# A change to a kernel

A Trainium2 kernel in Tile. Each change is traced through the code before it is run; then its result is given, and at the end why.

## The inputs

From the reference program:

~~~python
D_MODEL = 1024
BATCH = 1
SEQ = 512
DEPTH = 2
N_MIXERS = 2
CHUNK = 64
RMS_EPS = 1e-6
RWKV_HEAD = 64
RWKV_HEADS = D_MODEL // RWKV_HEAD
DECAY_LORA = max(32, int(round(1.8 * D_MODEL ** 0.5 / 32)) * 32)
A_LORA = max(32, int(round(1.8 * D_MODEL ** 0.5 / 32)) * 32)
GATE_LORA = max(32, int(round(0.6 * D_MODEL ** 0.8 / 32)) * 32)
GN_EPS = 64e-5
N_SHIFT_MIX = 6
SGU_BLOCK = 128
D_SGU = D_MODEL
SGU_GROUPS = 8
SGU_GROUP_DIM = D_SGU // SGU_GROUPS
LN_EPS = 1e-5
D_FF = -(-8 * D_MODEL // (3 * 256)) * 256
N_A = (DEPTH + 1) // N_MIXERS + (0 if N_MIXERS == 2 else 0)
N_B = DEPTH // N_MIXERS
kernel_name = "rwkv7_sgu_interleaved_sandwich_trunk"
_drawn_inputs = setup_inputs
def setup_inputs(seed: int = 0) -> dict:
    key = jax.random.key(seed)
    ks = jax.random.split(key, 32)
    D = D_MODEL
    nrm = lambda k, shape, scale: jax.random.normal(k, shape, jnp.float32) * scale
    return {
        "x": nrm(ks[0], (BATCH, SEQ, D), 1.0),
        "norm_gains": 1.0 + nrm(ks[1], (DEPTH, 4, D), 0.1),
        "rwkv_mix": jax.random.uniform(ks[2], (N_A, N_SHIFT_MIX, D), jnp.float32),
        "rwkv_w_rkv": nrm(ks[3], (N_A, 3, D, D), D ** -0.5),
        "rwkv_w0": jax.random.uniform(ks[4], (N_A, D), jnp.float32, -6.5, -1.5),
        "rwkv_w1": nrm(ks[5], (N_A, D, DECAY_LORA), D ** -0.5),
        "rwkv_w2": nrm(ks[6], (N_A, DECAY_LORA, D), 0.5 * DECAY_LORA ** -0.5),
        "rwkv_a0": nrm(ks[7], (N_A, D), 0.1),
        "rwkv_a1": nrm(ks[8], (N_A, D, A_LORA), D ** -0.5),
        "rwkv_a2": nrm(ks[9], (N_A, A_LORA, D), 0.5 * A_LORA ** -0.5),
        "rwkv_g1": nrm(ks[10], (N_A, D, GATE_LORA), D ** -0.5),
        "rwkv_g2": nrm(ks[11], (N_A, GATE_LORA, D), GATE_LORA ** -0.5),
        "rwkv_k_k": 0.85 + nrm(ks[12], (N_A, D), 0.05),
        "rwkv_k_a": 1.0 + nrm(ks[13], (N_A, D), 0.05),
        "rwkv_r_k": -0.04 + nrm(ks[14], (N_A, RWKV_HEADS, RWKV_HEAD), 0.02),
        "rwkv_gn_w": 1.0 + nrm(ks[15], (N_A, D), 0.1),
        "rwkv_gn_b": nrm(ks[16], (N_A, D), 0.02),
        "rwkv_w_o": nrm(ks[17], (N_A, D, D), D ** -0.5),
        "sgu_w_in": nrm(ks[18], (N_B, D, 2 * D_SGU), D ** -0.5),
        "sgu_b_in": nrm(ks[19], (N_B, 2 * D_SGU), 0.02),
        "sgu_ln_w": 1.0 + nrm(ks[20], (N_B, D_SGU), 0.1),
        "sgu_ln_b": nrm(ks[21], (N_B, D_SGU), 0.02),
        "sgu_ws": nrm(ks[22], (N_B, SGU_GROUPS, SGU_BLOCK, SGU_BLOCK), SGU_BLOCK ** -0.5),
        "sgu_bs": 1.0 + nrm(ks[23], (N_B, SGU_GROUPS, SGU_BLOCK), 0.1),
        "sgu_w_out": nrm(ks[24], (N_B, D_SGU, D), D_SGU ** -0.5),
        "ffn_w_gate": nrm(ks[25], (DEPTH, D, D_FF), D ** -0.5),
        "ffn_w_up": nrm(ks[26], (DEPTH, D, D_FF), D ** -0.5),
        "ffn_w_down": nrm(ks[27], (DEPTH, D_FF, D), D_FF ** -0.5),
    }
def setup_inputs(seed=0):
    import zlib
    import numpy as np
    out = dict(_drawn_inputs(seed))
    spreads = {}
    factors = {'rwkv_w1': 3.001,
     'rwkv_w2': 2.974,
     'rwkv_gn_b': 2.967,
     'sgu_b_in': 4.129,
     'sgu_ln_b': 7.808}
    for name, (base, spread) in spreads.items():
        noise = np.random.default_rng([zlib.crc32(name.encode()), seed]).standard_normal(out[name].shape)
        drawn = base * np.exp(spread * noise) if base else spread * noise
        out[name] = __import__('jax').numpy.asarray(drawn.astype(out[name].dtype))
    for name, factor in factors.items():
        out[name] = (out[name] * factor).astype(out[name].dtype)
    return out
~~~

## The kernel

This version passes the check below. Parts that the changes do not touch are left out, as marked.

~~~python
from contextlib import ExitStack
import concourse.bass as bass
import concourse.tile as tile
from concourse import mybir
from concourse.masks import make_identity
F32 = mybir.dt.float32
F32R = mybir.dt.float32r
I32 = mybir.dt.int32
AF = mybir.ActivationFunctionType
ALU = mybir.AluOpType
P = 128
T = 512
D = 1024
KT = D // P
TT = T // P
H2 = 8
C = 64
NC = T // C
DFF = 2816
NJ = DFF // P
RMS_EPS = 1e-6
GN_EPS = 64e-5
LN_EPS = 1e-5
LN_HALF = -0.6931471805599453
BANKS_RWKV = dict(pa=(0,), pl=(1, 2), pt=(3, 4), pb=(5, 6), pe=(0, 7, 3, 4), us=(0,), yp=(7,), mp=(5,), pf=(6,),
                  h0=(1, 3, 5, 7), h1=(2, 4, 0, 6), tr=(1, 2))
BANKS = dict(pa=(3, 4, 0, 7), pb=(1, 2, 5, 6), h0=(1, 2, 5, 6), h1=(3, 4, 0, 7), tr=(1, 2, 5, 6))
SLOTS = 17
E2 = 7
PLAN = "P0 E0 P1 E1 P2 E2 P3 E3 X0 F0 B0 F1 V0 V1 V2 V3 B1 S0 F2 S1 F3 N0 B2 N1 B3 S2 N2 S3 N3".split()
XV = "xxxessss"
XSLOTS = 13
LAG = 2
DECAY = 0.5 * 0.6065306597126334
class Norm:
    def __init__(self, trunk, col):
        self.k, self.col = trunk, col
        self.hT, self.xts, self.y = [], [], []
    def step(self, tt, xt):
        k, nc = self.k, self.k.nc
        if not self.hT:
            self.hT = [k.slot([P, 2, T], F32R, "hT") for _ in range(KT)]
        self.xts.append(xt)
        tok = slice(tt * P, (tt + 1) * P)
        gain = lambda kt: k.vec[self.col][:, kt:kt + 1]
        for srcs in k.rows_T(xt, lambda n: k.bank("tr", n)):
            for kt, src in srcs:
                nc.scalar.activation(self.hT[kt][:, 0, tok], src, AF.Copy, scale=gain(kt))
            for kt, src in srcs:
                nc.vector.scalar_tensor_tensor(self.hT[kt][:, 1, tok], src, gain(kt), self.hT[kt][:, 0, tok].bitcast(F32),
                                               op0=ALU.mult, op1=ALU.subtract)
    def finish(self):
        k = self.k
        junk = k.sm.tile([P, D], F32, name="hn", tag="hn", bufs=2)
        for xt in self.xts:
            s = [k.sumsq(xt[:, c:c + 512], junk[:, c:c + 512]) for c in (0, 512)]
            y = k.sm.tile([P, 1], F32, name="y2", tag="y2", bufs=8)
            self.y.append(k.rsqrt1(s[1], k.part(s[0], 1.0 / D, RMS_EPS), 1.0 / D, y))
    def row(self):
        k, nc = self.k, self.k.nc
        t = k.sm.tile([P, D], F32, name="hn", tag="hn", bufs=2)
        yb, dg = t[:, 0:T], t[:, T:2 * T]
        pt = k.bank("tr", "yb")
        for tt in range(TT):
            nc.gpsimd.tensor_scalar(dg[:, tt * P:(tt + 1) * P], k.ident, self.y[tt][:, 0:1], None, op0=ALU.mult)
        nc.tensor.matmul(pt, k.ones, dg, start=True, stop=True)
        nc.scalar.copy(yb, pt)
        return yb
class Trunk:
    def __init__(self, ctx, tc, ins, out):
        self.ctx, self.tc, self.nc = ctx, tc, tc.nc
        self.i = ins
        self.out = out
        nc = tc.nc
        ep = ctx.enter_context
        self.const = ep(tc.tile_pool(name="const", bufs=1))
        self.wp = ep(tc.tile_pool(name="wp", bufs=2))
        self.xp = ep(tc.tile_pool(name="xp", bufs=TT))
        self.f0p = ep(tc.tile_pool(name="f0p", bufs=2))
        self.gp = ep(tc.tile_pool(name="gp", bufs=2))
        self.sm = ep(tc.tile_pool(name="sm", bufs=4))
        self.sp = ep(tc.tile_pool(name="sp", bufs=1))
        self.wx, self.nw = None, 0
        self.side = nc.vector
        self.ps = ep(tc.tile_pool(name="ps", bufs=1, space=bass.MemoryType.PSUM))
        self.tags, self.turn = BANKS_RWKV, {}
        self.ident = self.const.tile([P, P], F32, name="ident")
        make_identity(nc, self.ident)
        self.ones = self.const.tile([P, P], F32, name="ones")
        nc.gpsimd.memset(self.ones, 1.0)
        nc.scalar.activation(self.small("rr"), self.ones[:, 0:1], AF.Sqrt)
    def bank(self, tag, name):
        use = self.tags[tag]
        n = self.turn.get(use, 0)
        self.turn[use] = n + 1
        return self.ps.tile([P, 512], F32, name=name, tag=f"b{use[n % len(use)]}", bufs=1)
    def pa(self, name="pa"):
        return self.bank("pa", name)
    def pb(self, name="pb"):
        return self.bank("pb", name)
    def accs(self, half):
        return [self.bank("h1" if half else "h0", "acc") for _ in range(TT)]
    def slot(self, shape, dt, name, tag="s"):
        if tag == "x":
            return self.sx.tile(shape, dt, name=name, tag="x", bufs=XSLOTS)
        return self.sp.tile(shape, dt, name=name, tag="s", bufs=SLOTS)
    def split(self, hi, lo, src):
        self.nc.scalar.copy(hi, src)
        self.nc.vector.tensor_tensor(lo, src, hi.bitcast(F32), op=ALU.subtract)
    def weight(self, src, pool=False, spare=None):
        nc = self.nc
        shape = [P] + list(src.shape[1:])
        raw = self.wp.tile(shape, F32, name="wraw", tag="wraw", bufs=2)
        nc.sync.dma_start(out=raw, in_=src)
        self.nw += 1
        wp = self.wx if self.wx and self.nw % 2 else self.wp
        if spare:
            hi, lo = (spare(n, shape, F32R) for n in ("whi", "wlo"))
        else:
            hi = wp.tile(shape, F32R, name="whi", tag="whi", bufs=2)
            lo = wp.tile(shape, F32R, name="wlo", tag="wlo", bufs=2)
        if pool:
            nc.scalar.copy(hi, raw)
            nc.gpsimd.tensor_tensor(lo, raw, hi.bitcast(F32), op=ALU.subtract)
        else:
            self.split(hi, lo, raw)
        return hi, lo
    def mm3(self, out, lhs, rhs, start, stop):
        mm = self.nc.tensor.matmul
        mm(out, lhs[0], rhs[0], start=start, stop=False)
        mm(out, lhs[0], rhs[1], start=False, stop=False)
        mm(out, lhs[1], rhs[0], start=False, stop=stop)
    def rsqrt(self, ss, n, scale, eps):
        nc, sm = self.nc, self.sm
        v = nc.vector
        a = sm.tile([P, n], F32, name="nr_a", tag="nr_a")
        v.tensor_scalar(a, ss, scale, eps, op0=ALU.mult, op1=ALU.add)
        h = sm.tile([P, n], I32, name="nr_h", tag="nr_h")
        v.tensor_scalar(h, a.bitcast(I32), 1, None, op0=ALU.arith_shift_right)
        y = sm.tile([P, n], F32, name="nr_y", tag="nr_y")
        v.tensor_scalar(y.bitcast(I32), h, -1.0, float(0x5F3759DF), op0=ALU.mult, op1=ALU.add)
        t = sm.tile([P, n], F32, name="nr_t", tag="nr_t")
        for _ in range(3):
            v.tensor_tensor(t, y, y, op=ALU.mult)
            v.scalar_tensor_tensor(t, t, -0.5, a, op0=ALU.mult, op1=ALU.mult)
            v.scalar_tensor_tensor(y, t, 1.5, y, op0=ALU.add, op1=ALU.mult)
        return y
    def bcast_row(self, row):
        t = self.gp.tile([P, D], F32, name="gain", tag="gain", bufs=2)
        self.nc.gpsimd.dma_start(out=t, in_=row.partition_broadcast(P))
        return t
    def small(self, name):
        return self.sm.tile([P, 1], F32, name=name, tag=name, bufs=6 if name in ("rc", "rh") else 4)
    def sumsq(self, src, junk):
        s = self.small("ss")
        self.nc.scalar.activation(junk, src, AF.Square, accum_out=s)
        return s
    def part(self, s, scale, eps):
        g = self.side
        c, h = self.small("rc"), self.small("rh")
        g.tensor_scalar(c, s, scale, eps, op0=ALU.mult, op1=ALU.add)
        g.tensor_scalar(h, s, -0.5 * scale, -0.5 * eps, op0=ALU.mult, op1=ALU.add)
        return c, h
    def rsqrt1(self, s, part, scale, y=None):
        nc, v = self.nc, self.nc.vector
        c, h = part
        r, m, t = (self.small(n) for n in ("rr", "rm", "rt"))
        y = self.small("ry") if y is None else y
        nc.scalar.activation(r, s, AF.Sqrt, scale=scale, bias=c[:, 0:1])
        self.side.tensor_scalar(m, s, -0.5 * scale, h[:, 0:1], op0=ALU.mult, op1=ALU.add)
        v.reciprocal(r, r)
        v.scalar_tensor_tensor(t, r, m[:, 0:1], r, op0=ALU.mult, op1=ALU.mult)
        v.scalar_tensor_tensor(y, t, 1.5, r, op0=ALU.add, op1=ALU.mult)
        return y
    def rows_T(self, xt, bank):
        for q in range(2):
            pt = bank("ptr")
            for j in range(4):
                kt = q * 4 + j
                self.nc.tensor.transpose(pt[:, j * P:(j + 1) * P], xt[:, kt * P:(kt + 1) * P], self.ident)
            yield [(q * 4 + j, pt[:, j * P:(j + 1) * P]) for j in range(4)]
    def prenorm(self, col):
        return Norm(self, col)
    def start_x(self, xts, norm):
        for tt in range(TT):
            norm.step(tt, xts[tt])
        norm.finish()
    def out_proj(self, acts, wrows, nk, row, xts, store=None, tail=3, norm=None, spare=None):
        nc = self.nc
        v = nc.vector
        gain = self.bcast_row(row)
        nu = nk // 2
        cols = [slice(0, 512), slice(512, 1024)]
        late = (1, 1) if spare else (0, tail)
        accs, f0, part = [None, None], [], []
        def mms(half, k, tt, w):
            tok = slice(tt * P, (tt + 1) * P)
            hi, lo = acts(k)
            self.mm3(accs[half][tt], (hi[:, tok], lo[:, tok]), w, k == 0, k == nk - 1)
        def unit(half, u):
            own = spare if half and u < nu - late[1] else None
            hi, lo = self.weight(wrows(u)[:, :, cols[half]], spare=own)
            return [(2 * u + j, (hi[:, j, :], lo[:, j, :])) for j in range(2)]
        def first(half):
            accs[half] = self.accs(half)
            for u in range(nu - late[half]):
                for k, w in unit(half, u):
                    for tt in range(TT):
                        mms(half, k, tt, w)
        def post0(tt, junk):
            acc = accs[0][tt]
            s = self.sumsq(acc, junk)
            if tt % 2 == 0:
                f0.append(self.f0p.tile([P, 2, 512], F32, name="f0", tag="f0", bufs=2))
            v.tensor_tensor(f0[-1][:, tt % 2, :], acc, gain[:, cols[0]], op=ALU.mult)
            part.append(self.part(s, 1.0 / D, RMS_EPS))
            if tt == (0 if spare else TT - 1):
                nc.scalar.activation(junk[:, 0:1], part[tt][0], AF.Sqrt)
        def post1(tt, hn):
            acc, lo, hi = accs[1][tt], hn[:, 0:512], hn[:, 512:1024]
            s = self.sumsq(acc, lo)
            v.tensor_tensor(hi, acc, gain[:, cols[1]], op=ALU.mult)
            y = self.rsqrt1(s, part[tt], 1.0 / D)
            for f, c in ((f0[tt // 2][:, tt % 2, :], cols[0]), (hi, cols[1])):
                v.scalar_tensor_tensor(xts[tt][:, c], f, y[:, 0:1], xts[tt][:, c], op0=ALU.mult, op1=ALU.add)
                if store is not None and tt == TT - 1:
                    nc.sync.dma_start(out=store[tt * P:(tt + 1) * P, c], in_=xts[tt][:, c])
            if store is not None and tt < TT - 1:
                nc.sync.dma_start(out=store[tt * P:(tt + 1) * P, :], in_=xts[tt])
        hn_tile = lambda: self.sm.tile([P, D], F32, name="hn", tag="hn", bufs=2)
# ... lines 231 to 236 left out
        for tt in range(TT):
            for half in range(2):
                for k, w in ends[half]:
                    mms(half, k, tt, w)
            if norm and tt >= LAG:
                norm.step(tt - LAG, xts[tt - LAG])
            hn = hn_tile()
            if spare:
                post0(tt, hn[:, 512:1024])
            post1(tt, hn)
        if norm:
            for tt in range(TT - LAG, TT):
                norm.step(tt, xts[tt])
            norm.finish()
    def ffn(self, li, xts, norm, store=None, nxt=None):
        nc = self.nc
        gains = self.i["norm_gains"]
        wg = self.i["ffn_w_gate"][li].rearrange("(kt p) n -> p kt n", p=P)
        wu = self.i["ffn_w_up"][li].rearrange("(kt p) n -> p kt n", p=P)
        wd = self.i["ffn_w_down"][li].rearrange("(u j p) n -> u p j n", p=P, j=2)
        acts = []
        hT, yb = norm.hT, None
        def products(j, ws, acc, a, b):
            for w, ps in zip(ws, acc):
                for kt in range(KT):
                    self.mm3(ps[:, a:b], (w[0][:, kt, :], w[1][:, kt, :]), (hT[kt][:, 0, a:b], hT[kt][:, 1, a:b]),
                             kt == 0, kt == KT - 1)
        first = []
        for j in range(NJ):
            if not first:
                for n in range(j, j + 1):
                    cols = slice(n * P, (n + 1) * P)
                    first.append(([self.weight(w[:, :, cols], pool=n < 2) for w in (wg, wu)],
                                  [self.pa("gu") for _ in range(2)]))
                halves = ((0, 256), (256, 512)) if j < 2 else ((0, 512),)
                for a, b in halves:
                    for ws, acc in first:
                        products(j, ws, acc, a, b)
            pp = first.pop(0)[1]
            sg = self.fp.tile([P, T], F32, name="sg", tag="sg", bufs=1)
            yb = norm.row() if yb is None else yb
            nc.vector.tensor_tensor(sg, pp[0], yb, op=ALU.mult)
            nc.scalar.activation(sg, sg, AF.Silu)
            nc.vector.tensor_tensor(sg, sg, pp[1], op=ALU.mult)
            nc.gpsimd.tensor_tensor(sg, sg, yb, op=ALU.mult)
            act = self.slot([P, 2, T], F32R, "act", "x" if j < XSLOTS else "s")
            self.split(act[:, 0, :], act[:, 1, :], sg)
            acts.append(act)
        self.out_proj(lambda k: (acts[k][:, 0, :], acts[k][:, 1, :]), lambda u: wd[u], NJ, gains[li, 3], xts, store, norm=nxt)
    def load_features(self):
        nc, i = self.nc, self.i
        col = lambda t: t.rearrange("(k p) -> k p", p=P)
        groups = [[("gains", i["norm_gains"].rearrange("l n (k p) -> (l n k) p", p=P), 8 * KT),
                   ("b_in", col(i["sgu_b_in"][0, 0:D]), KT)],
                  [("mix", i["rwkv_mix"][0].rearrange("c (k p) -> (c k) p", p=P), 6 * KT)] +
                  [(n, col(i[n][0]), KT) for n in ("rwkv_w0", "rwkv_a0", "rwkv_k_k", "rwkv_k_a", "rwkv_gn_w", "rwkv_gn_b")] +
                  [("rwkv_r_k", i["rwkv_r_k"][0].rearrange("(k h) n -> k (h n)", h=2), KT)]]
        self.vec, turns = {}, []
        for n, group in enumerate(groups):
            size = sum(cnt for _, _, cnt in group)
            rows = self.slot([P, D], F32, "frows")[0:size, 0:P]
            vecT = self.const.tile([P, size], F32, name=f"vecT{n}")
            at = 0
            for name, src, cnt in group:
                nc.sync.dma_start(out=rows[at:at + cnt, :], in_=src)
                self.vec[name] = vecT[:, at:at + cnt]
                at += cnt
            turns.append((vecT, rows, size))
        for n in range(8):
            self.vec[f"g{n // 4}{n % 4}"] = self.vec["gains"][:, n * KT:(n + 1) * KT]
        def turn(n):
            vecT, rows, size = turns[n]
            pt = self.bank("pl", "vt")
            nc.tensor.transpose(pt[:, 0:size], rows, self.ident[0:size, 0:size])
            nc.vector.tensor_copy(vecT, pt[:, 0:size])
        turn(0)
        self.features = lambda: turn(1)
    def rwkv(self, x0, nxt):
        nc, i, tc = self.nc, self.i, self.tc
        v, a, g = nc.vector, nc.scalar, nc.gpsimd
        mm = nc.tensor.matmul
        with ExitStack() as ctx:
            ep = ctx.enter_context
            rp = ep(tc.tile_pool(name="rp", bufs=1))
            dp = ep(tc.tile_pool(name="dp", bufs=1, space=bass.MemoryType.DRAM))
            Vd = dp.tile([T, D], F32, name="Vd")
            sa = [dp.tile([P, 2, NC, 2, C], F32, name="sa") for _ in range(4)]
            sb = [dp.tile([P, 2, NC, 2, C], F32, name="sb") for _ in range(4)]
            od = dp.tile([KT, P, T], F32, name="od")
            def e(name, shape=(P, T), dt=F32):
                return rp.tile(list(shape), dt, name=name, tag="e", bufs=2)
            def el(name, shape=(P, T), dt=F32):
                return rp.tile(list(shape), dt, name=name, tag="el", bufs=2)
            def e2(name, shape=(P, 2, T), dt=F32):
                return rp.tile(list(shape), dt, name=name, tag="e2", bufs=E2)
            def s4(name, shape, dt=F32):
                return self.slot(shape, dt, name)
            def xslot(name, shape, dt=F32):
                return self.xp.tile(shape, dt, name=name, tag="x", bufs=TT)
            def gslot(name, shape):
                return self.gp.tile(shape, F32, name=name, tag="gain", bufs=2)
            rmask = rp.tile([P, NC, C], mybir.dt.bfloat16, name="rmask")
            g.memset(rmask, 1.0)
            g.memset(rmask[:, :, 0:1], 0.0)
            bones = rp.tile([P, P], F32, name="bones")
# ... lines 342 to 344 left out
            lnh = rp.tile([P, 1], F32, name="lnh")
            g.memset(lnh, LN_HALF)
            tiny = rp.tile([P, 2], F32, name="tiny")
            g.memset(tiny[:, 0:1], -1e-24)
            g.memset(tiny[:, 1:2], 1e-24)
            hsel = rp.tile([P, 2], F32, name="hsel")
# ... lines 351 to 353 left out
            id32 = rp.tile([P, 32], F32, name="id32")
# ... lines 355 to 357 left out
            bd = lambda name, shape: rp.tile(shape, F32, name=name, tag="bd", bufs=1)
# ... lines 359 to 380 left out
            halfb = rp.tile([P, 2, KT], F32, name="halfb")
            v.tensor_scalar(halfb[:, 0, :], self.vec["rwkv_w0"], 0.5, None, op0=ALU.mult)
            v.tensor_scalar(halfb[:, 1, :], self.vec["rwkv_a0"], -0.5, None, op0=ALU.mult)
            hka = rp.tile([P, 2, KT], F32, name="hka")
            v.tensor_scalar(hka[:, 0, :], self.vec["rwkv_k_a"], -1.0, None, op0=ALU.mult)
            v.tensor_scalar(hka[:, 1, :], self.vec["rwkv_k_a"], -1.0, 2.0, op0=ALU.mult, op1=ALU.add)
            nkk = rp.tile([P, KT], F32, name="nkk")
# ... lines 388 to 390 left out
            omix = rp.tile([P, 48], F32, name="omix")
# ... lines 392 to 394 left out
            def mixed(c, kt):
                t = e("xs")
                a.activation(t, hk(kt), AF.Copy, scale=omixv(c, kt))
                v.scalar_tensor_tensor(t, hs(kt), mixv(c, kt), t, op0=ALU.mult, op1=ALU.add)
                return t
            def mixed_split(c, where):
                r = []
                for kt in range(KT):
                    t = mixed(c, kt)
                    new = dict(x=xslot, s=s4, e=e2)[where[kt]]
                    s = new("xsp", [P, 2, T], F32R)
                    self.split(s[:, 0, :], s[:, 1, :], t)
                    r.append(s)
                return r
# ... lines 409 to 424 left out
            hid = rp.tile([P, 2, T], F32R, name="hid", tag="hid", bufs=1)
            self.split(hid[:, 0, :], hid[:, 1, :], hf)
            def feat_proj(w, xs, p):
                acc = self.bank("pl", "proj")
                hi, lo = self.weight(w.rearrange("(kt p) n -> p kt n", p=P)[:, :, p * P:(p + 1) * P])
                for kt in range(KT):
                    self.mm3(acc, (hi[:, kt, :], lo[:, kt, :]), (xs[kt][:, 0, :], xs[kt][:, 1, :]), kt == 0, kt == KT - 1)
                return acc
            def kr_proj(b):
                o = []
                for w, xs, n in ((wrkv[1], xk, "k"), (wrkv[0], xr, "r")):
                    t = e2(n)
                    for q in q2:
                        a.copy(t[:, q, :], feat_proj(w, xs, 2 * b + q))
                    o.append(t)
                return o
            sg = rp.tile([P, 2, T], F32R, name="sg")
            sgb = rp.tile([96, T], F32R, name="sgb")
# ... lines 443 to 490 left out
            def small_split(name, src_fn, b):
                raw = rp.tile([P, 2 * P], F32, name=name, tag="ss_raw", bufs=1)
                src_fn(raw, slice(b * 2 * P, (b + 1) * 2 * P))
                hi = rp.tile([P, 2 * P], F32R, name=name + "h", tag="ss_hi", bufs=2)
                lo = rp.tile([P, 2 * P], F32R, name=name + "l", tag="ss_lo", bufs=2)
                self.split(hi, lo, raw)
                return hi, lo
            def load_wa2(raw, cs):
                nc.sync.dma_start(out=raw[0:64], in_=i["rwkv_w2"][0][:, cs])
                nc.sync.dma_start(out=raw[64:128], in_=i["rwkv_a2"][0][:, cs])
            def load_g2(raw, cs):
                nc.sync.dma_start(out=raw, in_=i["rwkv_g2"][0][0:P, cs])
            flat = lambda t: t.rearrange("p q t -> p (q t)")
            full = lambda t: t.rearrange("p b r -> p (b r)")[:, 0:1024].rearrange("p (t s) -> p t s", s=32)
            diag = lambda t: t[:, :, 0:512].rearrange("p b (t s) -> p b t s", s=32)
            def early(b, k, r):
                wh, wl = small_split("wa2", load_wa2, b)
                pc = rp.tile([P, 2, NC], F32, name="pc", tag="pc", bufs=4)
                pr = lambda q: 2 * b + q
                fcs = lambda q: slice(q * P, (q + 1) * P)
                if b % 2:
                    tws = bd("tws", [P, 2, 2, T])
                    tw, ta = tws[:, 0], tws[:, 1]
                    room = lambda name: self.sm.tile([P, 2, T], F32, name=name, tag="hn", bufs=2)
                else:
                    tw, ta = (self.f0p.tile([P, 2, T], F32, name=n, tag="f0", bufs=2) for n in ("tw", "ta"))
# ... lines 517 to 564 left out
                BN = rp.tile([P, TT, 2, 2], F32, name="bn", tag="bn", bufs=4)
# ... lines 566 to 574 left out
            def upper(t, base):
                g.affine_select(out=t, in_=t, compare_op=ALU.is_ge, fill=0.0, base=base, pattern=[[0, 4], [1, C]],
                                channel_multiplier=-1)
            inv = []
            def front(b, o):
                MV, ST, BX = {}, {}, {}
# ... lines 581 to 590 left out
                LA = e2("LA", (P, 2, NC, C))
                Dm = self.f0p.tile([P, 2, 528], F32, name="Dm", tag="f0", bufs=2)
# ... lines 593 to 623 left out
            def back(b, o):
# ... lines 625 to 629 left out
                LX = e2("LX", (P, 2, 528))
# ... lines 631 to 639 left out
                for j in range(15):
                    n = 15 - j
                    tm = rp.tile([P, 2, 64], F32, name="tm", tag="tm", bufs=1)
# ... lines 643 to 646 left out
                Dt = rp.tile([P, 16, 2, 32], F32, name="Dt", tag="hid", bufs=1)
                Dn = self.sm.tile([P, 16, 2, 32], F32, name="hn", tag="hn", bufs=2)
# ... lines 649 to 714 left out
            def scan(b, o, then=None):
                MV, pc = o["MV"], o["pc"]
                Y = xslot("Y", [P, TT, 2, P])
                def new_su(c):
                    su = rp.tile([P, 2, 2, C], F32, name="su", tag="su", bufs=4)
                    vv = Vd[c * C:(c + 1) * C, 2 * b * P:2 * b * P + 2 * P].rearrange("t (q h v) -> t q h v", q=2, h=2)
                    for hd in range(2):
                        nc.sync.dma_start(out=su[64 * (1 - hd):64 * (1 - hd) + 64, :, hd, :], in_=vv[:, :, hd, :])
                        if c == 0:
                            g.memset(su[64 * hd:64 * hd + 64, :, hd, :], 0.0)
                    return su
# ... lines 726 to 755 left out
            def group_norm(Y, tts):
# ... lines 757 to 760 left out
                mu = self.sm.tile([P, n4], F32, name="mu", tag="mu", bufs=2)
# ... lines 762 to 764 left out
                sq = self.sm.tile([P, n4, C], F32, name="hn", tag="hn", bufs=2)
                a.activation(sq.rearrange("p q v -> p (q v)"), yf, AF.Square)
                va = self.sm.tile([P, n4], F32, name="va", tag="va", bufs=2)
# ... lines 768 to 770 left out
            def bonus(b, o):
                fs = slice(b * 2 * P, (b + 1) * 2 * P)
                Vn = self.sm.tile([P, TT, 2, 2, C], F32, name="hn", tag="hn", bufs=2)
# ... lines 774 to 785 left out
            def gate_weights(b):
                fs = slice(b * 2 * P, (b + 1) * 2 * P)
                gh, gl = small_split("g2", load_g2, b)
                raw = rp.tile([96, 2 * P], F32, name="g2r", tag="ss_raw", bufs=1)
                for r in (0, 32, 64):
                    nc.sync.dma_start(out=raw[r:r + 32], in_=i["rwkv_g2"][0][P:160, fs])
                gx = rp.tile([96, 2 * P], F32R, name="g2x", tag="g2x", bufs=1)
                a.copy(gx, raw)
                v.tensor_tensor(gx[32:64], raw[32:64], gx[32:64].bitcast(F32), op=ALU.subtract)
                return gh, gl, gx
            def gated(b, Y, q, ob, w, tts):
# ... lines 797 to 807 left out
                v.tensor_tensor(ob[:, tok], gps[:, 0:n], ob[:, tok], op=ALU.mult)
            def finish(b, o, Y):
                tts = (0, 1, 2, 3)
                group_norm(Y, tts)
                w = gate_weights(b)
                for q, ob in enumerate(bonus(b, o)):
                    gated(b, Y, q, ob, w, tts)
                    nc.sync.dma_start(out=od[2 * b + q], in_=ob)
            OB, GW = [], []
            def finish_half(b, o, Y, tts):
                group_norm(Y, tts)
                for q, ob in enumerate(OB):
                    gated(b, Y, q, ob, GW[0], tts)
# ... lines 821 to 823 left out
            for n in PLAN:
# ... lines 825 to 846 left out
                else:
                    finish(b, ops[b], Y[b])
            oT = {}
            def acts(k):
                if k not in oT:
                    if k < 6 and k % 2 == 0:
                        oraw = s4("oraw", [P, 2, T])
                        nc.sync.dma_start(out=oraw, in_=od[k:k + 2].rearrange("q p t -> p q t"))
                        oT["raw"] = [oraw[:, 0, :], oraw[:, 1, :]]
                    oT[k] = s4("oT", [P, 2, T], F32R)
                    src = OB[k - 6] if k >= 6 else oT["raw"][k % 2]
                    for tok in (slice(0, 256), slice(256, 512)) if k >= 6 else (slice(0, 512),):
                        self.split(oT[k][:, 0, tok], oT[k][:, 1, tok], src[:, tok])
                return oT[k][:, 0, :], oT[k][:, 1, :]
            xts = [self.xp.tile([P, D], F32, name="x", tag="x", bufs=TT) for _ in range(TT)]
            for t in range(TT):
                nc.sync.dma_start(out=xts[t], in_=i["x"][0, t * P:(t + 1) * P, :])
            wo = i["rwkv_w_o"][0].rearrange("(u j p) n -> u p j n", p=P, j=2)
            norm = self.prenorm("g02") if nxt else None
            self.out_proj(acts, lambda u: wo[u], KT, i["norm_gains"][0, 1], xts, norm=norm, spare=e2)
            return xts, norm
    def sgu(self, xts, norm, nxt):
        nc, i = self.nc, self.i
        v, a, g = nc.vector, nc.scalar, nc.gpsimd
        mm = nc.tensor.matmul
        w_in = i["sgu_w_in"][0]
        hT = norm.hT
        wsr = self.slot([P, 8, P], F32, "wsr", "x")
        nc.gpsimd.dma_start(out=wsr, in_=i["sgu_ws"][0].rearrange("g i j -> i g j"))
        g.memset(wsr[0:64, :, 64:128], 0.0)
        wsT = self.slot([P, 8, P], F32, "wsT", "x")
        for q in range(2):
            pt = self.pa("wst")
            for j in range(4):
                nc.tensor.transpose(pt[:, j * P:(j + 1) * P], wsr[:, q * 4 + j, :], self.ident)
            a.copy(wsT[:, q * 4:q * 4 + 4, :].rearrange("p g i -> p (g i)"), pt)
        bv = self.bcast_row(i["sgu_b_in"][0, D:2 * D])
        vt = [self.slot([P, D], F32, "vt", "x") for _ in range(TT)]
        sums = [[], []]
        for half in range(2):
# ... lines 887 to 897 left out
            for tt in range(TT):
                v.scalar_tensor_tensor(vt[tt][:, hc], acc[tt], norm.y[tt][:, 0:1], bv[:, hc], op0=ALU.mult, op1=ALU.add)
                s = self.sm.tile([P, 1], F32, name="vs", tag="vs", bufs=8)
# ... lines 901 to 903 left out
        for tt in range(TT):
            mu = self.sm.tile([P, 2], F32, name="lmu", tag="lmu")
            v.tensor_tensor(mu[:, 0:1], sums[0][tt], sums[1][tt], op=ALU.add)
            v.tensor_scalar(mu[:, 1:2], mu[:, 0:1], -1.0 / D, None, op0=ALU.mult)
            junk = self.sm.tile([P, D], F32, name="hn", tag="hn", bufs=2)
# ... lines 909 to 911 left out
            v.scalar_tensor_tensor(vt[tt], vt[tt], mu[:, 1:2], lw, op0=ALU.add, op1=ALU.mult)
            v.scalar_tensor_tensor(vt[tt], vt[tt], rs[:, 0:1], lb, op0=ALU.mult, op1=ALU.add)
        yb = norm.row()
        uT = [self.slot([P, 2, T], F32, "uT", "x") for _ in range(4)]
        for m in range(KT):
            hi, lo = self.weight(w_in.rearrange("(kt p) n -> p kt n", p=P)[:, :, m * P:(m + 1) * P])
            acc = self.pa("u")
            for kt in range(KT):
                self.mm3(acc, (hi[:, kt, :], lo[:, kt, :]), (hT[kt][:, 0, :], hT[kt][:, 1, :]), kt == 0, kt == KT - 1)
            u = uT[m // 2][:, m % 2, :]
            v.tensor_tensor(u, acc, yb, op=ALU.mult)
            a.activation(u, u, AF.Gelu, bias=self.vec["b_in"][:, m:m + 1])
        bs = self.bcast_row(i["sgu_bs"][0].rearrange("g i -> (g i)"))
        acts = []
        for m in range(8):
            acc = self.pa("s")
            for tt in range(TT):
                mm(acc[:, tt * P:(tt + 1) * P], vt[tt][:, m * P:(m + 1) * P], wsT[:, m, :], start=True, stop=True)
            t = self.fp.tile([P, T], F32, name="sg", tag="sg", bufs=1)
            v.tensor_tensor(t.rearrange("p (b i) -> p b i", i=P), acc.rearrange("p (b i) -> p b i", i=P),
                            bs[:, m * P:(m + 1) * P].unsqueeze(1).broadcast_to([P, TT, P]), op=ALU.add)
            v.tensor_tensor(t, t, uT[m // 2][:, m % 2, :], op=ALU.mult)
            act = self.slot([P, 2, T], F32R, "act", "x" if m < 3 else "s")
            self.split(act[:, 0, :], act[:, 1, :], t)
            acts.append(act)
        wo = i["sgu_w_out"][0].rearrange("(u j p) n -> u p j n", p=P, j=2)
        self.out_proj(lambda k: (acts[k][:, 0, :], acts[k][:, 1, :]), lambda u: wo[u], KT, i["norm_gains"][1, 1], xts, tail=2, norm=nxt)
def build(tc, ins, out, only=None):
    with ExitStack() as ctx:
        k = Trunk(ctx, tc, ins, out)
        nc = tc.nc
        xts = [k.xp.tile([P, D], F32, name="x", tag="x", bufs=TT) for t in range(TT)]
        for t in range(TT):
            nc.sync.dma_start(out=xts[t], in_=ins["x"][0, t * P:(t + 1) * P, :])
        k.load_features()
        norm = None
        if only in (None, "rwkv"):
            xts, norm = k.rwkv(xts, only is None)
        if only != "rwkv":
            k.tags = BANKS
            k.fp = ctx.enter_context(tc.tile_pool(name="fp", bufs=1))
            k.wx = ctx.enter_context(tc.tile_pool(name="wx", bufs=2))
            k.sx = ctx.enter_context(tc.tile_pool(name="sx", bufs=1))
        def begin(col, norm):
            if norm is None:
                norm = k.prenorm(col)
                k.start_x(xts, norm)
            return norm
        if only in (None, "ffn"):
            nxt = k.prenorm("g10") if only is None else None
            k.ffn(0, xts, begin("g02", norm), out[0] if only else None, nxt)
            norm = nxt
        if only in (None, "sgu"):
            nxt = k.prenorm("g12") if only is None else None
            k.sgu(xts, begin("g10", norm), nxt)
            norm = nxt
        if only is None:
            k.ffn(1, xts, norm, out[0])
        elif only != "ffn":
            for t in range(TT):
                nc.sync.dma_start(out=out[0, t * P:(t + 1) * P, :], in_=xts[t])
_INS = ["x", "norm_gains", "rwkv_mix", "rwkv_w_rkv", "rwkv_w0", "rwkv_w1", "rwkv_w2", "rwkv_a0", "rwkv_a1", "rwkv_a2",
        "rwkv_g1", "rwkv_g2", "rwkv_k_k", "rwkv_k_a", "rwkv_r_k", "rwkv_gn_w", "rwkv_gn_b", "rwkv_w_o",
        "sgu_w_in", "sgu_b_in", "sgu_ln_w", "sgu_ln_b", "sgu_ws", "sgu_bs", "sgu_w_out",
        "ffn_w_gate", "ffn_w_up", "ffn_w_down"]
_OUTS = [((1, 512, 1024), "float32")]
def kernel(**inputs):
    import numpy as np
    import concourse.bacc as bacc
    from concourse.bass_utils import run_bass_kernel_spmd
    nc = bacc.Bacc("TRN2", target_bir_lowering=False, num_devices=1)
    arrays, ins = {}, {}
    for name in _INS:
        arr = np.ascontiguousarray(inputs[name])
        arrays[f"in_{name}_dram"] = arr
        ins[name] = nc.dram_tensor(f"in_{name}_dram", arr.shape, mybir.dt.from_np(arr.dtype), kind="ExternalInput").ap()
    outs = [nc.dram_tensor(f"out_{n}_dram", shape, mybir.dt.from_np(np.dtype(dt)), kind="ExternalOutput").ap()
            for n, (shape, dt) in enumerate(_OUTS)]
    with tile.TileContext(nc, schedule_with_timeline_sim=True) as tc:
        build(tc, ins, outs[0])
# ... lines 992 to 994 left out
~~~

## The check

Each version is built for the chip and then run in the instruction-level simulator with its race detector on. The run must end, and the outputs must be finite and agree with the reference within bounds. A version can fail by a data race, a semaphore race, a deadlock, NaN or inf, wrong values, a read of memory that it has not written, or a refusal by the build. The simulator fills memory that was never written with NaN and refuses most reads of bytes that still belong to an earlier tile. Tile gives a tile its slot at its first write; tiles of one tag take their slots in the order in which the code first writes them, while other ready work may be reordered; a deadlock over slots is found when the kernel is built.

## Change 1, to the kernel above

~~~diff
--- before.py
+++ after.py
@@ -24,7 +24,9 @@
 LN_HALF = -0.6931471805599453
 BANKS_RWKV = dict(pa=(0,), pl=(1, 2), pt=(3, 4), pb=(5, 6), pe=(0, 7, 3, 4), us=(0,), yp=(7,), mp=(5,), pf=(6,),
                   h0=(1, 3, 5, 7), h1=(2, 4, 0, 6), tr=(1, 2))
-BANKS = dict(pa=(3, 4, 0, 7), pb=(1, 2, 5, 6), h0=(1, 2, 5, 6), h1=(3, 4, 0, 7), tr=(1, 2, 5, 6))
+BANKS_F0 = dict(tr=(1, 2), R=(3, 4), Q=(5, 0), Z=(7, 6), h0=(1, 2, 4, 0), h1=(3, 5, 7, 6))
+BANKS_SGU = dict(tr=(1, 2), pa=(3, 5, 7, 6), h0=(1, 2, 4, 0), h1=(3, 5, 7, 6))
+BANKS_F1 = dict(tr=(1, 2), R=(4, 0), Q=(3, 5), Z=(7, 6), h0=(1, 2, 0, 5), h1=(4, 3, 7, 6))
 SLOTS = 17
 E2 = 7
 PLAN = "P0 E0 P1 E1 P2 E2 P3 E3 X0 F0 B0 F1 V0 V1 V2 V3 B1 S0 F2 S1 F3 N0 B2 N1 B3 S2 N2 S3 N3".split()
@@ -66,6 +68,52 @@
         nc.tensor.matmul(pt, k.ones, dg, start=True, stop=True)
         nc.scalar.copy(yb, pt)
         return yb
+class Mixed:
+    def __init__(self, trunk, row):
+        self.k, self.row = trunk, row
+        self.raw, self.b = {}, {}
+    def split(self, name, src, tag):
+        k = self.k
+        hi, lo = (k.slot([P, 4, 256], F32R, "bc", tag) for _ in range(2))
+        k.split(hi, lo, src)
+        self.b[name] = (hi, lo)
+    def step(self, tt, xt):
+        k, nc = self.k, self.k.nc
+        v = nc.vector
+        l = tt // 2
+        if tt == 0:
+            self.gain = k.bcast_row(self.row)
+        if tt % 2 == 0:
+            for j in range(2):
+                self.raw[j, l] = k.slot([P, 4, 256], F32, "braw")
+        t = k.sm.tile([P, D], F32, name="hn", tag="hn", bufs=2)
+        s = [k.sumsq(xt[:, c:c + 512], t[:, c:c + 512]) for c in (0, 512)]
+        y = k.rsqrt1(s[1], k.part(s[0], 1.0 / D, RMS_EPS), 1.0 / D)
+        v.scalar_tensor_tensor(t, xt, y[:, 0:1], self.gain, op0=ALU.mult, op1=ALU.mult)
+        for j in range(2):
+            pt = k.bank("tr", "ptr")
+            for n in range(4):
+                kt = 4 * j + n
+                nc.tensor.transpose(pt[:, n * P:(n + 1) * P], t[:, kt * P:(kt + 1) * P], k.ident)
+            nc.scalar.copy(self.raw[j, l][:, :, (tt % 2) * P:(tt % 2 + 1) * P], pt.rearrange("p (n t) -> p n t", n=4))
+        if tt == 1:
+            self.split(1, self.raw[0, 0], "s")
+            self.split(2, self.raw[1, 0], "s")
+    def finish(self):
+        pass
+    def combine(self):
+        k, v = self.k, self.k.nc.vector
+        b11, b21, b12, b22 = (self.raw[p] for p in ((0, 0), (1, 0), (0, 1), (1, 1)))
+        t1, t2 = (k.slot([P, 4, 256], F32, "tsum", "x") for _ in range(2))
+        v.tensor_tensor(t1, b11, b12, op=ALU.subtract)
+        self.split(5, t1, "x")
+        v.tensor_tensor(b12, b22, b12, op=ALU.subtract)
+        v.scalar_tensor_tensor(t2, b12, -1.0, b11, op0=ALU.mult, op1=ALU.subtract)
+        self.split(6, t2, "x")
+        self.split(7, b12, "x")
+        self.split(3, b22, "x")
+        v.scalar_tensor_tensor(b21, t2, -1.0, b21, op0=ALU.mult, op1=ALU.subtract)
+        self.split(4, b21, "x")
 class Trunk:
     def __init__(self, ctx, tc, ins, out):
         self.ctx, self.tc, self.nc = ctx, tc, tc.nc
@@ -181,10 +229,6 @@
             yield [(q * 4 + j, pt[:, j * P:(j + 1) * P]) for j in range(4)]
     def prenorm(self, col):
         return Norm(self, col)
-    def start_x(self, xts, norm):
-        for tt in range(TT):
-            norm.step(tt, xts[tt])
-        norm.finish()
     def out_proj(self, acts, wrows, nk, row, xts, store=None, tail=3, norm=None, spare=None):
         nc = self.nc
         v = nc.vector
@@ -250,39 +294,102 @@
             norm.finish()
     def ffn(self, li, xts, norm, store=None, nxt=None):
         nc = self.nc
+        v, a = nc.vector, nc.scalar
         gains = self.i["norm_gains"]
-        wg = self.i["ffn_w_gate"][li].rearrange("(kt p) n -> p kt n", p=P)
-        wu = self.i["ffn_w_up"][li].rearrange("(kt p) n -> p kt n", p=P)
+        wgu = [self.i[n][li].rearrange("(kt p) n -> p kt n", p=P) for n in ("ffn_w_gate", "ffn_w_up")]
         wd = self.i["ffn_w_down"][li].rearrange("(u j p) n -> u p j n", p=P, j=2)
-        acts = []
-        hT, yb = norm.hT, None
-        def products(j, ws, acc, a, b):
-            for w, ps in zip(ws, acc):
-                for kt in range(KT):
-                    self.mm3(ps[:, a:b], (w[0][:, kt, :], w[1][:, kt, :]), (hT[kt][:, 0, a:b], hT[kt][:, 1, a:b]),
-                             kt == 0, kt == KT - 1)
-        first = []
-        for j in range(NJ):
-            if not first:
-                for n in range(j, j + 1):
-                    cols = slice(n * P, (n + 1) * P)
-                    first.append(([self.weight(w[:, :, cols], pool=n < 2) for w in (wg, wu)],
-                                  [self.pa("gu") for _ in range(2)]))
-                halves = ((0, 256), (256, 512)) if j < 2 else ((0, 512),)
-                for a, b in halves:
-                    for ws, acc in first:
-                        products(j, ws, acc, a, b)
-            pp = first.pop(0)[1]
-            sg = self.fp.tile([P, T], F32, name="sg", tag="sg", bufs=1)
-            yb = norm.row() if yb is None else yb
-            nc.vector.tensor_tensor(sg, pp[0], yb, op=ALU.mult)
-            nc.scalar.activation(sg, sg, AF.Silu)
-            nc.vector.tensor_tensor(sg, sg, pp[1], op=ALU.mult)
-            nc.gpsimd.tensor_tensor(sg, sg, yb, op=ALU.mult)
-            act = self.slot([P, 2, T], F32R, "act", "x" if j < XSLOTS else "s")
-            self.split(act[:, 0, :], act[:, 1, :], sg)
-            acts.append(act)
-        self.out_proj(lambda k: (acts[k][:, 0, :], acts[k][:, 1, :]), lambda u: wd[u], NJ, gains[li, 3], xts, store, norm=nxt)
+        b = norm.b
+        acts, pairs, loads, seeded = [], {}, [0], []
+        g, u = slice(0, 256), slice(256, 512)
+        def quad(n, j, f):
+            pool, tag = ((self.wp, "wraw"), (self.f0p, "f0"), (self.gp, "gain"))[loads[0] % 3]
+            loads[0] += 1
+            t = pool.tile([P, 2, 4, P], F32, name="wq", tag=tag, bufs=2)
+            for m, w in enumerate(wgu):
+                nc.sync.dma_start(out=t[:, m], in_=w[:, 4 * j:4 * j + 4, (2 * n + f) * P:(2 * n + f + 1) * P])
+            return t
+        def product(ps, name, src, start=False):
+            self.nw += 1
+            wp = self.wx if self.nw % 2 else self.wp
+            hi, lo = (wp.tile([P, 2, 4, P], F32R, name=t, tag=t, bufs=2) for t in ("whi", "wlo"))
+            self.split(hi, lo, src)
+            bh, bl = b[name]
+            for m in range(2):
+                for kt in range(4):
+                    self.mm3(ps[:, 256 * m:256 * m + 256], (hi[:, m, kt], lo[:, m, kt]), (bh[:, kt], bl[:, kt]),
+                             start and m == 0 and kt == 0, m == 1 and kt == 3)
+        def wsum(x, y, out=None):
+            s = self.slot([P, 2, 4, P], F32, "wsum", "x") if out is None else out
+            v.tensor_tensor(s, x, y, op=ALU.add)
+            return s
+        def p1(n):
+            o = pairs[n] = dict(act=self.slot([P, 2, T], F32, "act"))
+            acts.append(o["act"])
+            o["a11"] = quad(n, 0, 0)
+            o["R"] = self.bank("R", "R")
+            product(o["R"], 1, o["a11"], True)
+            q = o["Q"] = self.bank("Q", "Q")
+            if len(seeded) < 2:
+                seeded.append(q)
+                bh = b[1][0]
+                nc.tensor.matmul(q, bh[:, 0, 0:P], bh[:, 0:2].rearrange("p k t -> p (k t)"), start=True, stop=True)
+            a.copy(q, o["R"])
+        def gate(dst, src, sg, sign=1.0):
+            a.activation(sg, src[:, g], AF.Silu, scale=sign)
+            if sign == 1.0:
+                v.tensor_tensor(dst, sg, src[:, u], op=ALU.mult)
+            else:
+                v.scalar_tensor_tensor(dst, src[:, u], sign, sg, op0=ALU.mult, op1=ALU.mult)
+        def p2(n):
+            o = pairs[n]
+            o["a12"] = quad(n, 1, 0)
+            product(o["R"], 2, o["a12"])
+            o["sg"] = self.fp.tile([P, 2, 256], F32, name="sg", tag="sg", bufs=1)
+            gate(o["act"][:, 0, g], o["R"], o["sg"][:, 0])
+        def p5(n):
+            o = pairs[n]
+            o["a21"], o["a22"] = quad(n, 0, 1), quad(n, 1, 1)
+            o["s"] = wsum(o["a21"], o["a22"])
+            o["Z"] = self.bank("Z", "Z")
+            product(o["Z"], 5, o["s"], True)
+            o["t"] = self.sm.tile([P, 2, T], F32, name="hn", tag="hn", bufs=2)
+            a.copy(o["t"][:, 0], o["Z"])
+        def p6(n):
+            o = pairs[n]
+            wsum(o["s"], o["a11"], o["s"])
+            product(o["Q"], 6, o["s"])
+            a.copy(o["t"][:, 1], o["Q"])
+        def p7(n):
+            o = pairs[n]
+            product(o["Q"], 7, wsum(o["a11"], o["a21"]))
+            o["cc"] = self.slot([P, 2, T], F32, "cc")
+            v.scalar_tensor_tensor(o["cc"][:, 1], o["Q"], -1.0, o["t"][:, 0], op0=ALU.mult, op1=ALU.subtract)
+        def p3(n):
+            o = pairs[n]
+            wsum(o["s"], o["a12"], o["s"])
+            product(o["Z"], 3, o["s"])
+            cc = o["cc"]
+            v.tensor_tensor(cc[:, 0], o["Z"], o["t"][:, 1], op=ALU.add)
+            a.activation(cc[:, :, g], cc[:, :, g], AF.Silu)
+            v.tensor_tensor(o["act"][:, :, u], cc[:, :, g], cc[:, :, u], op=ALU.mult)
+        def p4(n):
+            o = pairs[n]
+            product(o["Q"], 4, o["a22"])
+            gate(o["act"][:, 1, g], o["Q"], o["sg"][:, 1], -1.0)
+        for n in range(2):
+            p1(n)
+            p2(n)
+        norm.combine()
+        for n in range(NJ // 2):
+            for p in (p5, p6, p7, p3, p4) if n < 2 else (p1, p5, p6, p2, p7, p3, p4):
+                p(n)
+        halves = {}
+        def down(k):
+            if k not in halves:
+                t = halves[k] = self.slot([P, 2, T], F32R, "actw", "x" if k < XSLOTS else "s")
+                self.split(t[:, 0], t[:, 1], acts[k // 2][:, k % 2])
+            return halves[k][:, 0], halves[k][:, 1]
+        self.out_proj(down, lambda u: wd[u], NJ, gains[li, 3], xts, store, norm=nxt)
     def load_features(self):
         nc, i = self.nc, self.i
         col = lambda t: t.rearrange("(k p) -> k p", p=P)
@@ -311,7 +418,7 @@
             nc.vector.tensor_copy(vecT, pt[:, 0:size])
         turn(0)
         self.features = lambda: turn(1)
-    def rwkv(self, x0, nxt):
+    def rwkv(self, x0):
         nc, i, tc = self.nc, self.i, self.tc
         v, a, g = nc.vector, nc.scalar, nc.gpsimd
         mm = nc.tensor.matmul
@@ -862,7 +969,7 @@
             for t in range(TT):
                 nc.sync.dma_start(out=xts[t], in_=i["x"][0, t * P:(t + 1) * P, :])
             wo = i["rwkv_w_o"][0].rearrange("(u j p) n -> u p j n", p=P, j=2)
-            norm = self.prenorm("g02") if nxt else None
+            norm = Mixed(self, i["norm_gains"][0, 2])
             self.out_proj(acts, lambda u: wo[u], KT, i["norm_gains"][0, 1], xts, norm=norm, spare=e2)
             return xts, norm
     def sgu(self, xts, norm, nxt):
@@ -936,7 +1043,7 @@
             acts.append(act)
         wo = i["sgu_w_out"][0].rearrange("(u j p) n -> u p j n", p=P, j=2)
         self.out_proj(lambda k: (acts[k][:, 0, :], acts[k][:, 1, :]), lambda u: wo[u], KT, i["norm_gains"][1, 1], xts, tail=2, norm=nxt)
-def build(tc, ins, out, only=None):
+def build(tc, ins, out):
     with ExitStack() as ctx:
         k = Trunk(ctx, tc, ins, out)
         nc = tc.nc
@@ -944,32 +1051,18 @@
         for t in range(TT):
             nc.sync.dma_start(out=xts[t], in_=ins["x"][0, t * P:(t + 1) * P, :])
         k.load_features()
-        norm = None
-        if only in (None, "rwkv"):
-            xts, norm = k.rwkv(xts, only is None)
-        if only != "rwkv":
-            k.tags = BANKS
-            k.fp = ctx.enter_context(tc.tile_pool(name="fp", bufs=1))
-            k.wx = ctx.enter_context(tc.tile_pool(name="wx", bufs=2))
-            k.sx = ctx.enter_context(tc.tile_pool(name="sx", bufs=1))
-        def begin(col, norm):
-            if norm is None:
-                norm = k.prenorm(col)
-                k.start_x(xts, norm)
-            return norm
-        if only in (None, "ffn"):
-            nxt = k.prenorm("g10") if only is None else None
-            k.ffn(0, xts, begin("g02", norm), out[0] if only else None, nxt)
-            norm = nxt
-        if only in (None, "sgu"):
-            nxt = k.prenorm("g12") if only is None else None
-            k.sgu(xts, begin("g10", norm), nxt)
-            norm = nxt
-        if only is None:
-            k.ffn(1, xts, norm, out[0])
-        elif only != "ffn":
-            for t in range(TT):
-                nc.sync.dma_start(out=out[0, t * P:(t + 1) * P, :], in_=xts[t])
+        xts, norm = k.rwkv(xts)
+        k.fp = ctx.enter_context(tc.tile_pool(name="fp", bufs=1))
+        k.wx = ctx.enter_context(tc.tile_pool(name="wx", bufs=2))
+        k.sx = ctx.enter_context(tc.tile_pool(name="sx", bufs=1))
+        k.tags = BANKS_F0
+        nxt = k.prenorm("g10")
+        k.ffn(0, xts, norm, nxt=nxt)
+        k.tags = BANKS_SGU
+        norm = Mixed(k, ins["norm_gains"][1, 2])
+        k.sgu(xts, nxt, norm)
+        k.tags = BANKS_F1
+        k.ffn(1, xts, norm, store=out[0])
 _INS = ["x", "norm_gains", "rwkv_mix", "rwkv_w_rkv", "rwkv_w0", "rwkv_w1", "rwkv_w2", "rwkv_a0", "rwkv_a1", "rwkv_a2",
         "rwkv_g1", "rwkv_g2", "rwkv_k_k", "rwkv_k_a", "rwkv_r_k", "rwkv_gn_w", "rwkv_gn_b", "rwkv_w_o",
         "sgu_w_in", "sgu_b_in", "sgu_ln_w", "sgu_ln_b", "sgu_ws", "sgu_bs", "sgu_w_out",
~~~

### Trace

1. Inventory, in diff order.
- `BANKS` becomes `BANKS_F0`, `BANKS_SGU` and `BANKS_F1`, with tags `R`, `Q`, `Z`.
- New class `Mixed`: `braw` and two `bc` pairs in tag `s`, combined `bc` and `tsum` in tag `x`, normalised rows in `hn`, transposes through `tr`.
- `start_x` goes.
- `ffn` becomes a seven-product block multiplication: `quad` loads through `wraw`/`f0`/`gain`, sums in `x`, `act` and `cc` in `s`, `t` in `hn`, `sg` in `fp` (bufs=1), seeded PSUM `Q`.
- `rwkv`, `sgu` and `build` are rewired.

2. `Mixed.step`. At tt=0 the gain row is broadcast, and `braw` (0,0) and (1,0) are made. Each step squares two halves into `t`, then overwrites `t` with `xt*y*gain`. Four transposes per `pt` land as `[p, n, t]` in columns `(tt%2)*128` of `raw[j,l]`. tt=0 and 1 fill l=0; tt=2 and 3 fill l=1. Is raw(0,0) complete when `self.split(1, ...)` runs? That split stands under `if tt == 1`, after the second copy; yes.

3. Algebra. `combine` gives 5: b11-b12, 7: b22-b12, 6: -(b22-b12+b11), 3: b22, 4: b22-b12+b11-b21. The weight sums only add: s=a21+a22, then +a11, then +a12.
- With the first weight row negated this is Winograd's form. Q after 6 is a11·b11 + (S1+a11)·t2.
- `cc[:,1] = -Q - t0` is C22, and `cc[:,0] = Z + t1` is C12.
- Q after 4 is -C21, which `gate(..., -1.0)` turns round; R is C11.
- The in-place order holds: `t2` reads the new b12, and the split of 7 follows it. Values are sound if execution gets there.

4. PSUM bits. In `product`, only m=0, kt=0 has start=True. The Trainium skill's PSUM page says that clears the whole bank's bits, so m=1 columns overwrite first. Q has no start in its products and carries an ACT-written seed.
- Would product 6 overwrite that copy? The first two Q tiles get a 128×512 matmul with start=True before `a.copy(q, o["R"])`, setting every bit.
- In F0 those are banks 5 and 0, and nothing else starts there until `out_proj`. In F1 `seeded` is new, and banks 3 and 5 are seeded again. The copy stays and products add to it.

5. `quad` rotation. Load i shares a pool of two with i-6. For n≥2, a11, a21, a22, a12 have numbers 4n to 4n+3.
- a12(n) waits for a21(n-1), and a22(n) for a11(n-1), both last read in p7(n-1).
- a11(n) and a21(n) wait on tiles of n-2.
- In the prologue, load 6 (a21(1)) waits for load 0, last read in p7(0), and load 8 for load 2 or load 5, last read in p7(1) and p4(0). All are earlier in the code, so this closes.

6. Tag counts. In `x`: t1, t2 and ten `bc` make 12 of 13; then ten plus two sums. In `s`: 4 `bc`, 11 `act` and up to 2 `cc` make 17 of 17; after `combine` the `braw` are gone. At the end of F0, 9 `actw` and 8 `hT` make 17. Counts close; order is taken up in step 8.

7. Bank order. R(0)=one of 3/4, R(1)=the other; Q(0)=5, Q(1)=0; Z follows. R(2) waits for R(0), read last by p2(0), so no bank is held twice in the two-pair prologue. `tr` (1,2) reuses banks of finished accumulators, though the lines of `out_proj` that place `post0` are partly left out.

8. Prologue order. `for n in range(2): p1(n); p2(n)`, then `combine`, then p5, p6, p7, p3, p4 of n=0. `p2` makes `o["sg"] = self.fp.tile([P, 2, 256], F32, name="sg", tag="sg", bufs=1)`. Who ends sg(0)?
- p2(0) writes `o["sg"][:, 0]`.
- p4(0) is `gate(o["act"][:, 1, g], o["Q"], o["sg"][:, 1], -1.0)`, which writes and reads the other half of the same tile.
- sg(0) is therefore released only after p4(0). The only `sg` slot is wanted by p2(1), which stands before p4(0) in the code.

9. Could p2(1)'s gate merely be put off until after p4(0)? Other ready work may be reordered, so the question is whether p4(0) needs anything from p2(1). Direct data of pair 0: Q(0), Z(0), t(0), cc(0), all apart from pair 1. The tag `s` ties them, however.
- act(1) is made in p1(1) but first written in p2(1) by `v.tensor_tensor(dst, sg, src[:, u], op=ALU.mult)`, which needs sg(1).
- cc(0), also tag `s`, is first written in p7(0), later in the code.
- Tiles of one tag are first written in code order, so cc(0) cannot get its slot before act(1).

10. Does p4(0) need cc(0)? p7(0) has `v.scalar_tensor_tensor(o["cc"][:, 1], o["Q"], -1.0, o["t"][:, 0], ...)`, reading Q(0). `product(o["Q"], 4, o["a22"])` in p4(0) writes Q(0), so it waits for that read. The p4(0) gate reads the result. The circle:
- sg(1) waits for sg(0)'s release, after the p4(0) gate;
- the p4(0) gate waits for product 4, which waits for p7(0)'s write of cc(0);
- cc(0) waits in tag order for act(1);
- act(1) waits for sg(1).
A free `s` slot (4 `bc`, at most 4 `braw`, 2 `act`, of 17) does not help, because the order holds it, not the count.

11. Would the steady state do this? For n≥2 the order is p1, p5, p6, p2, p7, p3, p4, so sg(n) opens after p4(n-1) closed sg(n-1). Only the two-pair prologue overlaps `sg`. `t` in `hn`, with two buffers, opens in p5 and ends in p3, with no overlap.

12. Remaining places. In SGU tag `x` holds 2+4+4+3=13, as before, and `pa` sharing a key with `h1` still gives four distinct banks. `v_proj` is left out, so its bank tag is not judged. `norm.row` survives for SGU, where `nxt` is still a `Norm`.

13. Weighing. Algebra, PSUM bits and load rotation close. The circle in step 10 depends on code order and one-buffer `sg`, not on timing, so it is met on every schedule, while Tile places slots in F0. The forecast is a deadlock found at the build.

Verdict before the run: it deadlocks (chance of passing: 5 in 100).

### Result

The version deadlocked.

~~~text
DeadlockException: Deadlock detected!
Tile sg_5797 (needed by I-5798, InstActivation from kernel.py::338) is waiting for a slot of tag 'sg' (without tag= or offset=, a tile's tag is its name) of pool 'fp' (bufs=1); all of that tag's slots are held by sg_5727.
Tile wq_6617 (needed by I-6618, InstDMACopy from kernel.py::309) is waiting for a slot of tag 'f0' of pool 'f0p' (bufs=2); all of that tag's slots are held by wq_6190, wq_6419.
Tile wq_6654 (needed by I-6655, InstDMACopy from kernel.py::309) is waiting for a slot of tag 'wraw' of pool 'wp' (bufs=2); all of that tag's slots are held by wq_6385, wq_6488.
Tile whi_6259 (needed by I-6261, InstTensorCopy from kernel.py::156) is waiting for a slot of tag 'whi' (without tag= or offset=, a tile's tag is its name) of pool 'wx' (bufs=2); all of that tag's slots are held by whi_6122, whi_6196.
Tile Z_6195 (needed by I-6200, InstMatmult from kernel.py::178) is waiting for a slot of tag 'b7' of pool 'ps' (bufs=1); all of that tag's slots are held by Z_5834.
Tile wq_6651 (needed by I-6652, InstDMACopy from kernel.py::309) is waiting for a slot of tag 'gain' of pool 'gp' (bufs=2); all of that tag's slots are held by wq_6256, wq_6422.
Tile wsum_6522 (needed by I-6523, InstTensorTensor from kernel.py::323) is waiting for a slot of tag 'x' of pool 'sx' (bufs=13); all of that tag's slots are held by bc_5803, bc_5804, bc_5809, bc_5810, bc_5813, bc_5814, bc_5817, bc_5818, bc_5822, bc_5823, wsum_6193, wsum_6290, wsum_6425.
Tile Q_6185 (needed by I-6186, InstTensorCopy from kernel.py::336) is waiting for a slot of tag 'b5' of pool 'ps' (bufs=1); all of that tag's slots are held by Q_5693.
Tile whi_6292 (needed by I-6294, InstTensorCopy from kernel.py::156) is waiting for a slot of tag 'whi' (without tag= or offset=, a tile's tag is its name) of pool 'wp' (bufs=2); all of that tag's slots are held by whi_5959, whi_6227.
[cut]
~~~

## Trying a fix

Step 10 found this circle: `sg_5797`, needed by the activation of p2(1), waits for the only `fp` slot, held by `sg_5727` of pair 0. A repair must release sg between gates; one tile per gate does so without a second buffer.

~~~diff
--- before.py
+++ after.py
@@ -335,5 +335,6 @@
                 nc.tensor.matmul(q, bh[:, 0, 0:P], bh[:, 0:2].rearrange("p k t -> p (k t)"), start=True, stop=True)
             a.copy(q, o["R"])
-        def gate(dst, src, sg, sign=1.0):
+        def gate(dst, src, sign=1.0):
+            sg = self.fp.tile([P, 256], F32, name="sg", tag="sg", bufs=1)
             a.activation(sg, src[:, g], AF.Silu, scale=sign)
             if sign == 1.0:
@@ -345,6 +346,5 @@
             o["a12"] = quad(n, 1, 0)
             product(o["R"], 2, o["a12"])
-            o["sg"] = self.fp.tile([P, 2, 256], F32, name="sg", tag="sg", bufs=1)
-            gate(o["act"][:, 0, g], o["R"], o["sg"][:, 0])
+            gate(o["act"][:, 0, g], o["R"])
         def p5(n):
             o = pairs[n]
@@ -376,5 +376,5 @@
             o = pairs[n]
             product(o["Q"], 4, o["a22"])
-            gate(o["act"][:, 1, g], o["Q"], o["sg"][:, 1], -1.0)
+            gate(o["act"][:, 1, g], o["Q"], -1.0)
         for n in range(2):
             p1(n)
~~~

Each sg now ends with its own gate's multiplication, so p2(1) no longer waits for p4(0). In code order the live tiles fit: `x` at most 13, `s` at most 17, two `hn`, and every `quad` predecessor is finished. The tag keeps its size, since SGU's sg has T columns. What remains open is what the build never reached: the values, the seeded PSUM banks and the left-out lines of `out_proj` and `sgu`. Chance of passing: 80 in 100.

The patched version stopped with an error in the simulator.

~~~text
RuntimeError: I-5703: start=False matmul into R_5664 outside an open accumulation group in that PSUM bank (none started, already stopped, or the data belongs to another group): missing start=True?
~~~

### A second try, on top of the first

The run shows that the sg circle is gone and that the build now ends; a fault hidden behind it appears. In `product`, the last `mm3` has stop=True, so product 1 closes R's group with its 24th matmul. Then p1 seeds and copies Q, p2 loads a12 and splits it, and I-5703 is product 2's first matmul into R_5664: start=False after the stop, as the message says. Step 4 weighed only the bits. The same slip stands in Z with product 3 and in Q with products 6, 7 and 4; Q tiles from n=2 on never start a group. Every product needs its own start, its earlier sum added by VectorE. This also avoids reading an unclosed group. R's first sum can rest in the unused columns `u` of act, later sums in `t` and `cc`.

~~~diff
--- before.py
+++ after.py
@@ -300,5 +300,6 @@
         wd = self.i["ffn_w_down"][li].rearrange("(u j p) n -> u p j n", p=P, j=2)
         b = norm.b
-        acts, pairs, loads, seeded = [], {}, [0], []
+        acts, pairs, loads = [], {}, [0]
+        fv = lambda t: t.rearrange("p (f t) -> p f t", f=2)
         g, u = slice(0, 256), slice(256, 512)
         def quad(n, j, f):
@@ -309,5 +310,5 @@
                 nc.sync.dma_start(out=t[:, m], in_=w[:, 4 * j:4 * j + 4, (2 * n + f) * P:(2 * n + f + 1) * P])
             return t
-        def product(ps, name, src, start=False):
+        def product(ps, name, src, start=True):
             self.nw += 1
             wp = self.wx if self.nw % 2 else self.wp
@@ -329,10 +330,6 @@
             o["R"] = self.bank("R", "R")
             product(o["R"], 1, o["a11"], True)
-            q = o["Q"] = self.bank("Q", "Q")
-            if len(seeded) < 2:
-                seeded.append(q)
-                bh = b[1][0]
-                nc.tensor.matmul(q, bh[:, 0, 0:P], bh[:, 0:2].rearrange("p k t -> p (k t)"), start=True, stop=True)
-            a.copy(q, o["R"])
+            o["Q"] = self.bank("Q", "Q")
+            a.copy(o["act"][:, :, u], fv(o["R"]))
         def gate(dst, src, sign=1.0):
             sg = self.fp.tile([P, 256], F32, name="sg", tag="sg", bufs=1)
@@ -346,4 +343,5 @@
             o["a12"] = quad(n, 1, 0)
             product(o["R"], 2, o["a12"])
+            v.tensor_tensor(fv(o["R"]), fv(o["R"]), o["act"][:, :, u], op=ALU.add)
             gate(o["act"][:, 0, g], o["R"])
         def p5(n):
@@ -359,10 +357,12 @@
             wsum(o["s"], o["a11"], o["s"])
             product(o["Q"], 6, o["s"])
-            a.copy(o["t"][:, 1], o["Q"])
+            v.tensor_tensor(fv(o["t"][:, 1]), fv(o["Q"]), o["act"][:, :, u], op=ALU.add)
         def p7(n):
             o = pairs[n]
             product(o["Q"], 7, wsum(o["a11"], o["a21"]))
             o["cc"] = self.slot([P, 2, T], F32, "cc")
-            v.scalar_tensor_tensor(o["cc"][:, 1], o["Q"], -1.0, o["t"][:, 0], op0=ALU.mult, op1=ALU.subtract)
+            v.tensor_tensor(o["cc"][:, 0], o["t"][:, 1], o["t"][:, 0], op=ALU.add)
+            v.tensor_tensor(o["t"][:, 1], o["Q"], o["t"][:, 1], op=ALU.add)
+            v.scalar_tensor_tensor(o["cc"][:, 1], o["t"][:, 1], -1.0, o["t"][:, 0], op0=ALU.mult, op1=ALU.subtract)
         def p3(n):
             o = pairs[n]
@@ -370,5 +370,5 @@
             product(o["Z"], 3, o["s"])
             cc = o["cc"]
-            v.tensor_tensor(cc[:, 0], o["Z"], o["t"][:, 1], op=ALU.add)
+            v.tensor_tensor(cc[:, 0], o["Z"], cc[:, 0], op=ALU.add)
             a.activation(cc[:, :, g], cc[:, :, g], AF.Silu)
             v.tensor_tensor(o["act"][:, :, u], cc[:, :, g], cc[:, :, u], op=ALU.mult)
@@ -376,4 +376,5 @@
             o = pairs[n]
             product(o["Q"], 4, o["a22"])
+            v.tensor_tensor(o["Q"], o["Q"], o["t"][:, 1], op=ALU.add)
             gate(o["act"][:, 1, g], o["Q"], -1.0)
         for n in range(2):
~~~

Each product now opens and closes its own group, and VectorE supplies the sums R1+R2, R1+Q6, +Q7 and +Q4, and Z5+Z3 plus the Q sum, so all four blocks keep their values with seven products. act is first written in p1, yet tag `s` still peaks at 17. `t` lives until p4, one at a time in code order, so two `hn` buffers suffice. The left-out lines, rounding and the untested SGU path remain the risk. Chance of passing: 84 in 100.

The patched version passed the check.

The run confirms both patches together; the patched version was not run on a chip. It cures the deadlock. The groups are mended for the check, which gives up accumulation across products in PSUM: VectorE adds the sums, `t` stays held until `p4`, and gates share one `sg` buffer. The seven products stay. "Every product needs its own start" is too strong as a general rule: an open group may continue until its last product, if nothing reads it before then. "A repair must release sg between gates" is too strong as well: a second `sg` buffer would also break the circle of step 10, and so would an earlier first write of `act`. The second patch makes that earlier write in `p1`, but the first patch had removed the deadlock without it. No run tested a hunk alone.

## Why change 1 failed

The deadlock follows from the rule that tiles of one tag are first written in code order: a second pair cannot be postponed past a later tile of that tag. Before the change `sg` was opened and ended within one iteration of `j`, so one buffer was enough.

The message, which is cut, prints no entry for tag `s` in the part shown; that link rests on the code and the rule.

The second fault has its own rule, shown by the simulator's refusal: a matmul with start=False, issued as this kernel issues it, must fall in an accumulation group that is open in its bank. Here one matmul chain had been stopped before the next continued it. Before the change each chain ran from `kt == 0` to `kt == KT - 1` as one group.

By the Trainium skill's PSUM page, the last-matmul flag changes nothing on trn2 and the written bits stay set. The stop in `R` and `Z`, and the bits that the `seeded` matmuls left for `Q`, would therefore still let a chip accumulate; for this second fault only the checker objects, and the patch cures it for the check.

On a chip. The build stops while the instructions are being ordered, so no program exists and nothing reaches a chip.

The trace in hindsight. The forecast was right. Steps 8 to 10 decided it and hold; the link through tag `s` stays inferred.

Step 5 is false at n=2: "a12(n) waits for a21(n-1), and a22(n) for a11(n-1)". There `a12` is load 11, in tag `gain`, while `a21(1)` is load 6, in `wraw`; `a22` is load 10, in `f0`, while `a11(1)` is load 2, in `gain`. Also "a11(n) and a21(n) wait on tiles of n-2" fails there for a21: load 6 takes the slot of load 0, so load 9 waits for load 3 or load 6, `a12(1)` or `a21(1)`.

Step 6's "ten plus two sums" holds within one pair; the stop shows ten `bc` and three `wsum`, all 13.

Step 4 reasoned about the bits alone and passed over the stop at the end of `product`, so step 13's "PSUM bits ... close" did not carry over to the check: the second run refused product 2. Steps 7 and 12 left `out_proj` and `v_proj` open; the patched version passed with them unchanged.

To carry over. When a prologue starts two pairs before the first is finished, check that every tile opened in an early phase and reused in a late one has a slot per open pair. Where it has not, follow first-write order in shared tags before assuming that the second pair can simply be postponed. When a sum in PSUM is carried over several products, follow the start and stop of its group as well as its bits.
